# A change to a kernel

A Trainium2 kernel in Tile. Each change is traced through the code before it is run; then its result is given, and at the end why.

## The inputs

From the reference program:

~~~python
D_MODEL = 1024
BATCH = 1
SEQ = 1024
DEPTH = 2
A_WIDTH = 512
A_CONV = 3
B_WIDTH = 512
B_CONV = 31
C_HEADS = 8
C_HEAD_DIM = 64
IDX_HEADS = 8
IDX_DIM = 32
TOPK_MAX = 256
DIFF_HEADS = 4
DIFF_HEAD_DIM = 64
NUM_BUCKETS = 32
MAX_DISTANCE = 128
N_ATTN_HEADS = C_HEADS + DIFF_HEADS
N_GROUPS = 4
EXPERTS_PER_GROUP = 8
N_EXPERTS = N_GROUPS * EXPERTS_PER_GROUP
TOP_E = 2
D_EXPERT = 512
Q_BLOCK = 128
MOE_BLOCK = 128
EPS = 1e-6
N_EVEN = (DEPTH + 1) // 2
N_ODD = DEPTH // 2
AB_SIZES = (A_WIDTH, A_WIDTH, A_WIDTH, B_WIDTH, B_WIDTH)
AB_IN = 3 * A_WIDTH + 2 * B_WIDTH
C_WIDTH = C_HEADS * C_HEAD_DIM
DIFF_QK = DIFF_HEADS * 2 * DIFF_HEAD_DIM
DIFF_V = DIFF_HEADS * 2 * DIFF_HEAD_DIM
CD_SIZES = (C_WIDTH, C_WIDTH, C_WIDTH, IDX_HEADS * IDX_DIM, IDX_DIM, IDX_HEADS, DIFF_QK, DIFF_QK, DIFF_V)
CD_IN = 3 * C_WIDTH + IDX_HEADS * IDX_DIM + IDX_DIM + IDX_HEADS + 2 * DIFF_QK + DIFF_V
kernel_name = 'hybrid_conv_sparse_diff_hmoe_trunk'
~~~

The reference program's inputs, by name, type and shape:

~~~text
x: float32 [1, 1024, 1024]
c: float32 [1, 1024]
positions: int32 [1, 1024]
rel_bias: float32 [32, 12]
norm_g: float32 [2, 2, 1024]
final_norm_g: float32 [1024]
ada_w: float32 [2, 1024, 6144]
ada_b: float32 [2, 6144]
ab_w_in: float32 [1, 1024, 2560]
ab_conv_a: float32 [1, 3, 512]
ab_conv_b: float32 [1, 31, 512]
ab_conv_b_bias: float32 [1, 512]
ab_ln_g: float32 [1, 512]
ab_ln_b: float32 [1, 512]
ab_w_out: float32 [1, 1024, 1024]
cd_w_in: float32 [1, 1024, 3368]
diff_lam: float32 [1, 4, 64]
diff_norm_g: float32 [1, 128]
cd_w_out: float32 [1, 1024, 1024]
moe_wr_g: float32 [2, 1024, 4]
moe_br_g: float32 [2, 4]
moe_wr_e: float32 [2, 1024, 32]
moe_br_e: float32 [2, 32]
moe_w_gate: float32 [2, 32, 1024, 512]
moe_w_up: float32 [2, 32, 1024, 512]
moe_w_down: float32 [2, 32, 512, 1024]
~~~

## The kernel

This version passes the check below. Parts that the changes do not touch are left out, as marked.

~~~python
import math
from contextlib import ExitStack
import numpy as np
import concourse.bass as bass
import concourse.tile as tile
from concourse import mybir
from concourse.bass import ds
F32 = mybir.dt.float32
F32R = mybir.dt.float32r
BF = mybir.dt.bfloat16
I32 = mybir.dt.int32
AF = mybir.ActivationFunctionType
OP = mybir.AluOpType
AX = mybir.AxisListType
PSUM = bass.MemoryType.PSUM
DRAM = bass.MemoryType.DRAM
P = 128
D = 1024
T = 1024
NT = T // P
KT = D // P
DE = 512
NE = 32
# ... lines 24 to 30 stand in the diff
PRE = (9, 0, 0, 1, 1)
FIRST = (2, 1)
NX = 4
SA = lambda nu, i: 1
SB = lambda nu, i: int(i<6)
RS = 1.2977233423563007e-20
def rd(a, off, *dims):
    return bass.AP(tensor=a.tensor, offset=a.offset + off, ap=[list(d) for d in dims])
class Trunk:
    def mark(self, name):
        pass
    def __init__(self, tc, es, ins, out):
# ... lines 43 to 46 left out
        pool = lambda name, bufs, **kw: es.enter_context(tc.tile_pool(name=name, bufs=bufs, **kw))
# ... lines 48 to 50 left out
        self.sm = pool("sm", 2)
# ... lines 52 to 59 left out
    def ps(self, shape=(P, 512), dt=F32, name="ps"):
        return self.psp.tile(list(shape), dt, name=name, tag="ps")
    def ps2(self, name="ps2"):
        return self.psd.tile([P, 2, 512], F32, name=name, tag="ps2")
# ... lines 64 to 67 left out
    def consts(self):
        nc, c = self.nc, self.const
        self.io = io = c.tile([P, P], I32, name="io")
        nc.gpsimd.iota(io, pattern=[[1, P]], base=0, channel_multiplier=-1)
        self.ident = c.tile([P, P], F32, name="ident")
        nc.vector.tensor_scalar(self.ident, io, 0.0, None, op0=OP.is_equal)
        self.ones = c.tile([P, P], F32, name="ones")
        nc.vector.memset(self.ones, 1.0)
        self.iota_e = c.tile([P, NE], F32, name="iota_e")
        nc.gpsimd.iota(self.iota_e, pattern=[[1, NE]], base=0, channel_multiplier=0,
                       allow_small_or_imprecise_dtypes=True)
        self.iota_m = c.tile([P, NE], F32, name="iota_m")
        nc.vector.tensor_scalar(self.iota_m, self.iota_e, -1.0, float(NE - 1), op0=OP.mult, op1=OP.add)
# ... lines 81 to 92 stand in the diff
        self.col_e = self.tokf[:NE, 0:1]
        self.col_m = c.tile([NE, 1], F32, name="col_m")
        nc.vector.tensor_scalar(self.col_m, self.col_e, -1.0, float(NE - 1), op0=OP.mult, op1=OP.add)
        self.capr = c.tile([NE, NE], F32, name="capr")
        r0 = 0
        for r in range(1, NE + 1):
            if r == NE or CAPS[r] != CAPS[r0]:
                nc.vector.memset(self.capr[:, r0:r], float(CAPS[r0]))
                r0 = r
        self.spacer = c.tile([1, 1], F32, name="spacer")
        self.gd = self.dr.tile([4, D], F32, name="gd")
    def rstd_steps(self, dst, ss, n, n_el=D, eps=EPS):
        V = self.nc.vector
# ... lines 106 to 109 left out
        V.tensor_scalar(y.bitcast(I32), v.bitcast(I32), 1, 0x3fffffff, op0=OP.logical_shift_right, op1=OP.bitwise_xor)
        yield 1
        V.tensor_scalar(y, y, RS, None, op0=OP.mult)
# ... lines 113 to 126 left out
    def cond(self):
# ... lines 128 to 130 left out
        nc.scalar.activation(ct, ct, AF.Silu)
# ... lines 132 to 149 left out
    def ada_put(self, l, m, src):
        V = self.nc.vector
# ... lines 152 to 158 left out
        elif m % 3 == 0:
# ... lines 160 to 170 left out
    def ada_steps(self, jobs, ahead=2, direct=False, mid=None):
        nc = self.nc
        steps = [(l, m, h, kh) for l, m in jobs for h in range(2) for kh in range(2)]
        pend, later, turn = {}, {}, None
        def load(n):
            if n >= len(steps):
                return
            l, m, h, kh = steps[n]
# ... lines 179 to 182 left out
        def put(l, m, s, n):
# ... lines 184 to 186 left out
            def rd_():
                t = self.sm.tile([P, 4, KT], F32, name="adr", tag="adr")
                nc.gpsimd.dma_start(t, rd(self.sA, q * 4 * D, (KT, P), (D, 4), (1, KT)))
                def fin():
                    c = self.sm.tile([P, KT], F32, name="adc", tag="adc")
                    nc.vector.tensor_reduce(c, t.rearrange("p r k -> p k r"), axis=AX.X, op=OP.add)
# ... lines 193 to 201 left out
        for n, (l, m, h, kh) in enumerate(steps):
            load(n + ahead)
            wt = pend.pop(n)
# ... lines 205 to 215 left out
            if kh == 1:
                nc.scalar.activation(s[:, h * 512:(h + 1) * 512], pa, AF.Copy)
# ... lines 218 to 221 left out
                elif h == 1:
                    put(l, m, s, n)
            for f in later.pop(n, []):
# ... lines 225 to 228 left out
        for n in range(len(steps), len(steps) + 8):
            for f in later.pop(n, []):
                f()
    def gate_bcast(self, n, lo=0, width=D, part=P, tile_=None, p0=0):
        t = tile_ if tile_ is not None else self.t4([P, width], name="gb")
        self.nc.scalar.dma_start(t[p0:p0 + part], rd(self.gd, n * D + lo, (0, part), (1, width)))
        return t
    def norm_rows(self, xn, x, r):
        self.nc.scalar.activation(xn.rearrange("p (k j) -> p j k", k=KT), x.rearrange("p (j k) -> p j k", k=KT),
                                  AF.Copy, scale=r)
# ... lines 239 to 246 left out
    def moe_begin(self, l):
# ... lines 248 to 257 left out
        nc.gpsimd.memset(ini, float(PAD))
        nc.scalar.dma_start(slots.rearrange("(p b) c -> p (b c)", p=P), ini)
        rt = self.sm.tile([P, 384], F32, name="rt", tag="sc3", bufs=1)
# ... lines 261 to 267 left out
        lt = self.t4([P, D], name="lg")
        self.mo = dict(l=l, rt=rt, after=self.dr.tile([1, 1], F32, name=f"after{l}"), val=val, wr=wr, gr=wt[:2, 512:], br=br, slots=slots, xs=self.dr.tile([T, D], F32, name=f"xs{l}"),
                       xd=self.dr.tile([T, D], F32, name=f"xd{l}"),
                       lg=lt[:, 0:288].rearrange("p (i c) -> p i c", c=36), sl=lt[:2, 512:768].rearrange("p (a b) -> p a b", a=2), scr=self.t4([P, D], name="rscr"), ohs=[], sc=[])
    def moe_fold(self):
        nc, m = self.nc, self.mo
# ... lines 274 to 281 left out
    def moe_pre(self):
        nc, m = self.nc, self.mo
        m["xgs"] = [self.t4([P, D], name="xg") for _ in range(3)]
        for t in m["xgs"]:
            nc.gpsimd.memset(t, 0.0)
    def moe_gate_row(self):
        nc, m = self.nc, self.mo
        nc.scalar.dma_start(m["gr"], rd(self.gd, (2 * m["l"] + 1) * D, (512, 2), (1, 512)))
        for c, w in ((0, 64), (1, 32)):
            s = m["sl"][:, c]
            for p0 in range(0, P, w):
                nc.gpsimd.memset(s[:, p0:p0 + w], float(p0 // w % 2))
            nc.vector.tensor_scalar(s, s, self.tokf[:2, 0:1], None, op0=OP.is_equal)
    def moe_gates(self):
        nc, m = self.nc, self.mo
        t = self.w8([P, 2, D], name="G")
        self.G = t[:, 0]
        self.Gh = t[:, 1].rearrange("p (a b) -> p a b", a=2)
        for c in range(4):
            lhsT = self.ident[:2, c:c + 1].to_broadcast([2, P]) if c < 2 else m["sl"][:, c - 2]
            pg = self.ps()
            nc.tensor.matmul(pg, lhsT=lhsT, rhs=m["gr"], start=True, stop=True)
            nc.scalar.activation(t[:, c // 2, c % 2 * 512:(c % 2 + 1) * 512], pg, AF.Copy)
    def moe_tile_sq(self, i, h):
        m = self.mo
# ... lines 307 to 312 left out
    def moe_tile_r(self, i):
        m = self.mo
        ss = m.pop(("ss", i))
# ... lines 316 to 319 left out
    def moe_tile(self, i):
        m = self.mo
        xn = m.pop(("xn", i))
        self.norm_rows(xn, self.xi(i), m["r", i])
        q = self.nc.scalar if i >= FIRST[0] - 1 else self.nc.sync
        q.dma_start(m["xs"][i * P:(i + 1) * P, :], xn)
        q.dma_start(m["xd"][i * P:(i + 1) * P, 512:], self.xi(i)[:, 512:])
        if i % 2:
            self.xt[i // 2] = None
    def moe_tile_pe(self, i):
        nc, m = self.nc, self.mo
        hT = self.t4([P, KT, P], name="hTt")
        x = self.xi(i)
        for q in range(2):
            pt = self.ps((P, 4, P))
            for k in range(4):
                nc.tensor.transpose(pt[:, k, :], x[:, q * 4 + k::KT], self.ident)
            nc.scalar.activation(hT[:, q * 4:q * 4 + 4, :], pt, AF.Copy)
        m["hT", i] = hT
    def moe_tile_mm(self, i):
        nc, m = self.nc, self.mo
        hT = m.pop(("hT", i))
        pl = m["pl", i] = self.ps((P, 36))
        for k in range(KT):
            nc.tensor.matmul(pl, lhsT=hT[:, k, :], rhs=m["wr"][:, k, :], start=(k == 0), stop=(k == KT - 1))
    def moe_tile_lg(self, i):
        m = self.mo
        self.nc.vector.scalar_tensor_tensor(m["lg"][:, i, :], m.pop(("pl", i)), m["r", i], m["br"],
                                            op0=OP.mult, op1=OP.add)
    def xpose(self, xn, hT, n, a, s):
        nc = self.nc
        for q in range(2):
            pt = self.ps((P, 4, n))
            for k in range(4):
                nc.tensor.transpose(pt[:, k, :], xn[:n, (q * 4 + k) * P:(q * 4 + k + 1) * P], self.ident[:n, :n])
            for k in range(4):
                kk = q * 4 + k
                if q:
                    nc.scalar.activation(hT[:, kk, :n], pt[:, k, :], AF.Identity, bias=s[:, kk:kk + 1],
                                         scale=a[:, kk:kk + 1])
                else:
                    nc.vector.tensor_scalar(hT[:, kk, :n], pt[:, k, :], a[:, kk:kk + 1], s[:, kk:kk + 1],
                                            op0=OP.mult, op1=OP.add)
    def route_steps(self, i0, i1, c0=0):
        nc, tc, m = self.nc, self.tc, self.mo
        V = nc.vector
        n = i1 - i0
        lg = m["lg"][:, i0:i1, :]
# ... lines 368 to 377 left out
        red = lambda o, i_, op: V.tensor_reduce(o, i_, axis=AX.X, op=op)
        bc = lambda t, c: t[:, :, None].to_broadcast([P, n, c])
        lgg, lge = lg[:, :, 0:NG], lg[:, :, NG:]
# ... lines 381 to 408 left out
        V.tensor_tensor(sub, lgg, bc(gm, NG), op=OP.subtract)
# ... lines 410 to 432 left out
        V.tensor_tensor(ohs, roh[0], roh[1], op=OP.add)
        pc = self.ps((P, n, NE))
        mm = [(pc, self.tri[:, 0], ohs)]
        for t0, tl, o in m["ohs"]:
# ... lines 437 to 440 left out
        for k, (o, l_, r_) in enumerate(mm):
            nc.tensor.matmul(o, lhsT=l_, rhs=r_, start=(k == 0), stop=(k == len(mm) - 1))
        m["ohs"].append((i0, n, ohs))
        V.tensor_tensor(m2, m2, m1, op=OP.subtract)
        nc.scalar.activation(sub, sub, AF.Exp)
        nc.scalar.activation(m2, m2, AF.Exp)
        V.tensor_scalar(ev, ev, -1.0, float(NE), op0=OP.mult, op1=OP.add)
# ... lines 448 to 459 left out
        pt = sm(n)
        V.tensor_scalar(m1, m2, 1.0, None, op0=OP.add)
# ... lines 462 to 464 left out
        V.tensor_tensor(pt, pt, m1, op=OP.mult)
# ... lines 466 to 471 left out
        V.scalar_tensor_tensor(di, posk, float(NE), ev, op0=OP.mult, op1=OP.add)
        for k in range(2):
            for j in range(n):
                nc.gpsimd.memset(self.spacer, 0.0)
                st = nc.gpsimd.indirect_dma_start(
                    out=m["slots"], out_offset=bass.IndirectOffsetOnAxis(ap=di[:, k, j:j + 1], axis=0),
                    in_=val[:, j, k, :], in_offset=None)
# ... lines 479 to 481 left out
    def count(self, name):
        nc, m = self.nc, self.mo
        pc = self.ps((P, NE + 1))
        k, last = 0, sum(tl for _, tl, _ in m["ohs"]) - 1
        for _, tl, o in m["ohs"]:
            for j in range(tl):
                nc.tensor.matmul(pc[:, 0:NE], lhsT=self.tri[:, 1], rhs=o[:, j, :], start=(k == 0), stop=(k == last))
                k += 1
        k = 0
        for _, tl, o in m["ohs"]:
            for j in range(tl):
                nc.tensor.matmul(pc[:NE, NE:], lhsT=o[:, j, :], rhs=self.tri[:, 1, 0:1], start=(k == 0), stop=(k == last))
                k += 1
        return pc[:, 0:NE], pc[:NE, NE:]
    def route_first(self):
        nc, m = self.nc, self.mo
        V = nc.vector
        m["tab"] = self.t4([P, D], name="tab")
        t = m["tab"][:, 704:708 + 4 * NE]
        br, bcol, kr = t[:, 0:NE], t[:NE, 4 * NE:4 * NE + 1], t[:, NE:2 * NE]
        mx, fc = t[:, 4 * NE + 1:4 * NE + 3], t[:NE, 4 * NE + 3:4 * NE + 4]
        far = float(1 << 19)
        row, col = self.count("first")
        V.scalar_tensor_tensor(kr, row, float(NE), self.iota_m, op0=OP.mult, op1=OP.add)
        V.scalar_tensor_tensor(fc, col, float(NE), self.col_m, op0=OP.mult, op1=OP.add)
        V.tensor_reduce(mx[:, 0:1], kr, axis=AX.X, op=OP.min)
        V.tensor_scalar(br, kr, mx[:, 0:1], far, op0=OP.is_le, op1=OP.mult)
        V.tensor_tensor(br, br, kr, op=OP.add)
        V.tensor_reduce(mx[:, 1:2], br, axis=AX.X, op=OP.min)
        ef = self.sm.tile([1, 2], I32, name="ef", tag="ef", bufs=1)
# ... lines 512 to 517 left out
        V.tensor_tensor(br, br, kt, op=OP.add)
        V.tensor_scalar(bcol, fc, mx[:NE, 0:1], -far, op0=OP.is_le, op1=OP.mult)
        V.tensor_scalar(fc, fc, mx[:NE, 1:2], -far, op0=OP.is_le, op1=OP.mult)
        V.tensor_tensor(bcol, bcol, fc, op=OP.add)
        V.tensor_tensor(br, br, self.iota_m, op=OP.add)
        V.tensor_tensor(bcol, bcol, self.col_m, op=OP.add)
        m["rf"] = br, bcol, t[:, NE:2 * NE], t[:NE, 3 * NE:4 * NE], fc, mx
        m["ef"] = ef
    def route_heavy(self):
        nc, m = self.nc, self.mo
        V = nc.vector
        br, bcol, kr, R, kc, mx = m["rf"]
        far = float(1 << 19)
        row, col = self.count("heavy")
        V.scalar_tensor_tensor(kr, row, float(NE), br, op0=OP.mult, op1=OP.add)
        V.scalar_tensor_tensor(kc, col, float(NE), bcol, op0=OP.mult, op1=OP.add)
        V.tensor_reduce(mx[:, 0:1], kr, axis=AX.X, op=OP.max)
        eh = self.sm.tile([1, 1], I32, name="eh", tag="eh", bufs=1)
# ... lines 536 to 538 left out
        V.tensor_tensor(br, br, kr, op=OP.add)
        V.tensor_scalar(kc, kc, mx[:NE, 0:1], far, op0=OP.is_ge, op1=OP.mult)
        V.tensor_tensor(bcol, bcol, kc, op=OP.add)
# ... lines 542 to 544 left out
    def route_rank(self):
        nc, m = self.nc, self.mo
        V = nc.vector
        br, bcol, kr, R, kc, mx = m["rf"]
        row, col = self.count("all")
        cc = mx[:NE, 1:2]
        V.scalar_tensor_tensor(kr, row, float(NE), br, op0=OP.mult, op1=OP.add)
        V.scalar_tensor_tensor(kc, col, float(NE), bcol, op0=OP.mult, op1=OP.add)
# ... lines 553 to 556 left out
        pe = self.ps((NE, 2, NE))
        nc.tensor.matmul(pe[:, 0], lhsT=self.col_e.to_broadcast([NE, NE]), rhs=R, start=True, stop=True)
        nc.tensor.matmul(pe[:, 1], lhsT=cc.to_broadcast([NE, NE]), rhs=R, start=True, stop=True)
        eid = self.sm.tile([1, NE], I32, name="eid", tag="eid", bufs=1)
        V.tensor_copy(eid, pe[:1, 0])
        t = m["tab"][:NE, 480:480 + 2 * NE].rearrange("p (a b) -> p a b", b=NE)
        V.tensor_copy(t, pe)
        m["er"] = t
        return eid
    def lists(self):
        nc, m = self.nc, self.mo
        V = nc.vector
# ... lines 569 to 589 stand in the diff
        er = m["er"]
        e, c = er[:, 0], er[:, 1]
        t = m["tab"][:NE, 544:544 + 4 * NE].rearrange("p (a b) -> p a b", b=NE)
        ti = m["tab"][:NE, 672:672 + NE].bitcast(I32)
        nb, inc, ot, st = (t[:, j] for j in range(4))
        V.tensor_tensor(nb, c, self.capr, op=OP.subtract)
        V.tensor_scalar(ti, nb, 0.0, 127.0, op0=OP.max, op1=OP.add)
        V.tensor_scalar(ti, ti, 7, None, op0=OP.arith_shift_right)
        V.tensor_copy(nb, ti)
        V.tensor_tensor_scan(inc, self.ones[:NE, :NE], nb, 0.0, op0=OP.mult, op1=OP.add)
        V.tensor_tensor(nb, inc, nb, op=OP.subtract)
        V.tensor_scalar(ot, nb, self.col_e, None, op0=OP.is_le)
        V.scalar_tensor_tensor(ot, inc, self.col_e, ot, op0=OP.is_gt, op1=OP.mult)
# ... lines 603 to 609 stand in the diff
        yield
        po = self.ps((1, 2, NE))
        for j in range(2):
            nc.tensor.matmul(po[:, j], lhsT=c2[:, j:j + 1], rhs=self.ident[:NE, :NE], start=True, stop=True)
        oe = self.sm.tile([1, 2 * NE + 1], I32, name="oe", tag="oe", bufs=1)
        V.tensor_copy(oe[:, :2 * NE], po.rearrange("p a b -> p (a b)"))
        V.tensor_copy(oe[:, 2 * NE:], inc[:1, NE - 1:NE])
        m["oe"] = oe
    def load_expert(self, l, es):
        ws = [{} for _ in es]
        for _ in self.load_steps(l, es, ws):
            pass
        return ws
    def load_steps(self, l, es, ws):
        nc = self.nc
        G, U, W = (self.i[n] for n in ("moe_w_gate", "moe_w_up", "moe_w_down"))
        for h in range(2):
            for e, wt in zip(es, ws):
                for n, src in (("g", G), ("u", U)):
                    t = self.w8([P, 4, DE], name="w" + n)
                    nc.sync.dma_start(t, src[l, ds(e, 1)].rearrange("o (p k) c -> p (o k) c", p=P)[:, h * 4:h * 4 + 4, :])
                    wt[n, h] = t
                    yield
        for h in range(2):
            for e, wt in zip(es, ws):
                t = self.w8([P, 2, D], name="wd")
                nc.sync.dma_start(t, W[l, ds(e, 1)].rearrange("o (p k) c -> p (o k) c", p=P)[:, h * 2:h * 2 + 2, :])
                wt["d", h] = t
                yield
    def blk_x(self, l, b):
        n = b["n"]
        xT = self.t4([P, KT, P], name="xT")
        self.xpose(b["xg"], xT, n, self.cols["a", l, 1], self.cols["s", l, 1])
        b["xT"] = xT
    def blk_gu(self, b, k0, k1):
# ... lines 645 to 653 stand in the diff
                                     start=(k == 0), stop=(k == KT - 1))
        else:
            c = 64 // len(ws)
            for k in range(k0, k1):
                for j, t in enumerate("gu"):
                    for q, w in enumerate(ws):
                        o = 64 * j + c * q
                        nc.tensor.matmul(pg[o:o + c], lhsT=xT[:, k, c * q:c * q + c], rhs=w[t, k // 4][:, k % 4, :],
                                         start=(k == 0), stop=(k == KT - 1))
    def blk_act(self, b):
        nc = self.nc
        n, pg = b["n"], b.pop("ps")
        hb = self.t4([P, 2, DE], name="hb")
        pv = lambda t: t.rearrange("p (k j) -> p j k", k=4)
        nv = lambda t: t.rearrange("p (j k) -> p j k", k=4)
# ... lines 669 to 674 stand in the diff
        b["hb"] = hb
    def blk_h(self, b):
# ... lines 677 to 682 stand in the diff
            nc.tensor.transpose(pt[:, k, :], hb[p0:p0 + n, 1, k * P:(k + 1) * P], self.ident[p0:p0 + n, p0:p0 + n])
        nc.scalar.activation(hT[:, :, :n], pt, AF.Copy)
        b["hT"] = hT
    def blk_dn(self, b, xd):
# ... lines 687 to 693 stand in the diff
                for h in range(2):
                    nc.tensor.matmul(py[h], lhsT=hT[:, k, :], rhs=ws[0]["d", k // 2][:, k % 2, h * 512:(h + 1) * 512],
                                     start=(k == 0), stop=(k == 3))
            nc.vector.scalar_tensor_tensor(yt.rearrange("p (h c) -> p h c", h=2), p2, b["gate"],
                                           self.G.rearrange("p (h c) -> p h c", h=2), op0=OP.mult, op1=OP.mult)
            m = b["rows"]
            nc.gpsimd.memset(self.spacer, 0.0)
            nc.gpsimd.indirect_dma_start(
                out=xd, out_offset=bass.IndirectOffsetOnAxis(ap=b["a"][0][:m], axis=0), in_=yt[:m], in_offset=None,
                bounds_check=T - 1, oob_is_err=False, compute_op=OP.add)
        else:
            py = self.ps()
            c = 64 // len(ws)
            for k in range(4):
                for h in range(2):
                    for q, w in enumerate(ws):
                        o = c * (h + 2 * q)
                        nc.tensor.matmul(py[o:o + c], lhsT=hT[:, k, c * q:c * q + c],
                                         rhs=w["d", k // 2][:, k % 2, h * 512:(h + 1) * 512],
                                         start=(k == 0), stop=(k == 3))
            nc.vector.scalar_tensor_tensor(yt[:, :512], py, b["gate"], self.Gh[:, len(ws) - 1], op0=OP.mult, op1=OP.mult)
            for q in range(len(ws)):
                ps = slice(2 * c * q, 2 * c * q + 2 * c)
                nc.gpsimd.memset(self.spacer, 0.0)
                nc.gpsimd.indirect_dma_start(
                    out=xd.rearrange("a (h c) -> (a h) c", h=2),
                    out_offset=bass.IndirectOffsetOnAxis(ap=b["a"][q][:2 * c], axis=0), in_=yt[ps, :512], in_offset=None,
                    bounds_check=2 * T - 1, oob_is_err=False, compute_op=OP.add)
    def moe_experts(self, l, eid, tab, xd, ahead):
        nc, tc, m = self.nc, self.tc, self.mo
        xs, xgs = m["xs"], m["xgs"]
        blocks = []
        for item in ORDER:
            r = item[0]
            if len(item) == 2:
                bl = [(4, 64, 64)]
            elif r < 2:
# ... lines 731 to 736 stand in the diff
                bl = [(2, 64, CAPS[r])]
            for j, (c, n, rows) in enumerate(bl):
                blocks.append(dict(item=item, c=c, n=n, rows=rows, first=(j == 0)))
        def reg(eng, r):
# ... lines 741 to 751 stand in the diff
                t = tab[:, b["c"], ds(e, 1), :].rearrange("p o c -> p (o c)")
                nc.gpsimd.tensor_copy(li[:p], t[:p, 0:2])
                nc.gpsimd.tensor_copy(lg[p * q:p * q + p], t[p * q:p * q + p, 2:3])
                b["a"].append(li)
            sts = []
            for q, li in enumerate(b["a"]):
                if q:
                    nc.gpsimd.memset(self.spacer, 0.0)
                sts.append(nc.gpsimd.indirect_dma_start(
                    out=b["xg"][n * q:n * q + n], out_offset=None, in_=xs,
                    in_offset=bass.IndirectOffsetOnAxis(ap=li[:n, 0:1], axis=0),
                    bounds_check=T - 1, oob_is_err=False))
            if len(sts) > 1:
                tc.declare_no_dep(sts[1].ins, sts[0].ins, reason="rows differ")
            b["a"] = [li[:, 1:2] for li in b["a"]]
        self.lists2(tab)
        gather(blocks[0], 0)
        gather(blocks[1], 1)
        self.moe_gates()
# ... lines 771 to 776 stand in the diff
            xgs.append(self.t4([P, D], name="xg"))
            nc.gpsimd.memset(xgs[-1], 0.0)
        self.blk_x(l, blocks[0])
        prev = None
        cur = None
        for k, b in enumerate(blocks):
            if b["first"]:
                it = b["item"]
                if it == ORDER[0]:
                    cur = m["w0"]
                    for _ in m["ld0"]:
                        pass
                elif it == ORDER[1]:
# ... lines 790 to 792 left out
                else:
                    cur = self.load_expert(l, [reg(nc.sync, r) for r in it])
            b["w"] = cur
            if k == 0:
                for j in range(3, NX):
                    gather(blocks[j], j)
            if k + NX < len(blocks):
                gather(blocks[k + NX], k)
# ... lines 801 to 804 left out
            if prev is not None:
                self.blk_dn(prev, xd)
# ... lines 807 to 817 left out
        nc.sync.dma_start(m["after"], prev["hb"][127:128, 1, 0:1])
        res = ahead()
        self.blk_h(prev)
        self.blk_dn(prev, xd)
# ... lines 822 to 825 left out
        with tc.For_i(0, n, 1) as j:
            e = nc.sync.value_load(oe[0:1, ds(j, 1)], min_val=0, max_val=NE - 1)
            s0 = nc.sync.value_load(oe[0:1, ds(j + NE, 1)], min_val=0, max_val=T)
            lf = self.sm.tile([P, 3], F32, name="lf", tag="lf", bufs=1)
            nc.sync.dma_start(lf, sv[ds(s0, P), ds(e, 1), :].rearrange("p o c -> p (o c)"))
            lc = self.sm.tile([P, 2], I32, name="lc", tag="lc", bufs=1)
            nc.vector.tensor_copy(lc, lf[:, 0:2])
            b = dict(item=(0,), n=P, rows=P, gate=lf[:, 2:3], a=[lc[:, 1:2]])
            b["xg"] = xgs[0]
            nc.gpsimd.indirect_dma_start(
                out=xgs[0], out_offset=None, in_=xs,
                in_offset=bass.IndirectOffsetOnAxis(ap=lc[:, 0:1], axis=0),
                bounds_check=T - 1, oob_is_err=False)
# ... lines 839 to 843 left out
            self.blk_dn(b, xd)
        return res
    def moe_first(self):
        nc, m = self.nc, self.mo
# ... lines 848 to 852 left out
    def moe(self, ahead):
        m = self.mo
# ... lines 855 to 863 left out
        tab = self.lists()
        if 1:
            self.nc.sync.dma_start(m["after"], tab[0:1, 0, 0, 0:1])
            load(PRE[3], "ld0", "ld1")
        self.mark("moe exp")
        xd = m["xd"]
        res = self.moe_experts(l, eid, tab, xd, ahead)
        self.mo = None
        self.mark("combine")
        return xd, res
    def split(self, raw, hi, lo, heavy=False):
        nc = self.nc
        nc.scalar.activation(hi, raw, AF.Copy)
        (nc.gpsimd if heavy else nc.vector).tensor_tensor(lo, raw, hi.bitcast(F32), op=OP.subtract)
# ... lines 878 to 882 left out
    def load_w(self, src, off, pitch, rows, width):
        t = self.w8([P, rows, width], name="wraw")
        self.nc.sync.dma_start(t, rd(src, off, (rows * pitch, P), (pitch, rows), (1, width)))
        return t
    def split_w(self, t, rows, width):
        hi = self.w8([P, rows, width], F32R, name="whi")
        lo = self.w8([P, rows, width], F32R, name="wlo")
        self.split(t, hi, lo)
        return hi, lo
    def make_hT(self, l, half, hi, lo, on_pool=(), on_dve=()):
        nc = self.nc
        a, s = self.cols["a", l, 0], self.cols["s", l, 0]
        h = half
        ts = {}
        def parts(k):
            t = ts.pop(k, None)
            if t is None:
                return
            oh, ol = hi[k // 2][:, k % 2, h * 512:(h + 1) * 512], lo[k // 2][:, k % 2, h * 512:(h + 1) * 512]
            if k in on_pool:
                nc.gpsimd.tensor_scalar(oh, t, 1.0, 0.0, op0=OP.mult, op1=OP.add)
            else:
                nc.scalar.activation(oh, t, AF.Copy)
            nc.vector.tensor_tensor(ol, t, oh.bitcast(F32), op=OP.subtract)
        for k in range(KT):
            pt = self.ps((P, 4, P))
            for q in range(4):
                nc.tensor.transpose(pt[:, q, :], self.xi(4 * h + q)[:, k::KT], self.ident)
# ... lines 911 to 924 left out
    def conv_mixer(self):
        nc = self.nc
        V, A, PE = nc.vector, nc.scalar, nc.tensor
        W = self.i["ab_w_in"]
# ... lines 929 to 933 left out
        def load(n):
            if n < len(order):
                nm, p = order[n]
                if nm == "gv":
                    t = raws[n] = self.w8([P, 8, 256], name="wraw")
                    for j, c0 in enumerate((col["glu"], col["val"])):
# ... lines 940 to 955 left out
        for h in range(2):
            for k in range(KT):
                pt = self.ps((P, 4, P))
                for q in range(4):
                    PE.transpose(pt[:, q, :], self.xi(4 * h + q)[:, k::KT], self.ident)
                pf = pt.rearrange("p q t -> p (q t)")
                o = xnT[k // 2][:, k % 2, h * 512:(h + 1) * 512]
                if k % 2:
                    A.activation(o, pf, AF.Copy)
# ... lines 965 to 967 left out
        pv = self.ps((P, 2, P))
        PE.transpose(pv[:, 0, :124], vec[:124, 0], self.ident[:124, :124])
        PE.transpose(pv[:, 1, :24], vec[:24, 1], self.ident[:24, :24])
        V.tensor_copy(self.c0[:, 384:508], pv[:, 0, :124])
        V.tensor_copy(self.c0[:, 508:532], pv[:, 1, :24])
        self.xt = None
        for n, _ in enumerate(first):
            if n == 6:
                nxt = self.split_w(raws.pop(0), 8, 256)
        self.mark("d0 hT")
# ... lines 978 to 997 left out
        cb, lg, lb = (self.c0[:, 520 + 4 * j:524 + 4 * j] for j in range(3))
# ... lines 999 to 1009 left out
        def lnorm(h):
            hs = slice(h * 512, (h + 1) * 512)
            p2 = self.ps2()
            pm, pvr = p2[:, 0], p2[:, 1]
# ... lines 1014 to 1042 left out
            for b in range(4):
                V.tensor_tensor(u[b][:, hs], u[b][:, hs], rr, op=OP.mult)
                A.activation(u[b][:, hs], u[b][:, hs], AF.Silu, bias=lb[:, b:b + 1], scale=lg[:, b:b + 1])
                yield 0.7
        def drain(t):
            while fill and t > 0:
                d = next(fill[0], None)
                if d is None:
                    fill.pop(0)
# ... lines 1052 to 1054 left out
        for n, (nm, p) in enumerate(order):
# ... lines 1056 to 1062 left out
            for j in range(4):
# ... lines 1064 to 1069 left out
                if True:
# ... lines 1071 to 1085 left out
                    elif nm == "gv":
# ... lines 1087 to 1148 left out
    def out_begin(self, W, small=False):
        ws = self.ows = {}
        todo = [(1, 0), (1, 1), (0, 0), (0, 1)]
        raw = [self.out_raw(W, 0, *todo[0])]
        for n, (q, r) in enumerate(todo):
# ... lines 1154 to 1156 left out
            if small and q:
                hi, lo = self.t4([P, 2, 512], F32R, name="whi4"), self.t4([P, 2, 512], F32R, name="wlo4")
                rs = slice(0, 2)
            else:
                if r == 0:
                    hi, lo = self.w8([P, 4, 512], F32R, name="whi"), self.w8([P, 4, 512], F32R, name="wlo")
# ... lines 1163 to 1165 left out
    def out_proj(self, ys, W, gate):
        nc, V = self.nc, self.nc.vector
        ws = self.ows
        def prep(h, q):
            hi = lo = None
            for r in range(2):
                t = self.out_raw(W, h, q, r)
                if h and q:
                    hi, lo = self.t4([P, 2, 512], F32R, name="whi4"), self.t4([P, 2, 512], F32R, name="wlo4")
                    ws[h, 2 * q + r] = hi, lo
                    self.split(t, hi, lo, heavy=True)
                else:
                    if r == 0:
                        hi, lo = self.w8([P, 4, 512], F32R, name="whi"), self.w8([P, 4, 512], F32R, name="wlo")
# ... lines 1180 to 1182 left out
        def steps(n):
# ... lines 1184 to 1261 left out
        last = self.route_steps(i, NT, 400)
# ... lines 1263 to 1266 left out
        nc, V = self.nc, self.nc.vector
# ... lines 1268 to 1278 left out
        V.tensor_scalar(self.lam, self.lam, self.lam0, None, op0=OP.add)
# ... lines 1280 to 1287 left out
    def attn_any(self, ys, xd):
        nc, tc = self.nc, self.tc
        V, A, PE = nc.vector, nc.scalar, nc.tensor
        W = self.i["cd_w_in"]
# ... lines 1292 to 1295 left out
        hT = [self.w8([P, 2, T], name="ahT") for _ in range(4)]
# ... lines 1297 to 1338 left out
        with tc.For_i(0, T, P) as j0:
# ... lines 1340 to 1343 left out
            pq = col("pq", I32)
# ... lines 1345 to 1407 left out
            def softmax(r, q0, k0, bias, mask):
# ... lines 1409 to 1412 left out
                L = t4("L")
# ... lines 1414 to 1433 left out
            def pv(L, c0, n):
                vt = self.t4([P, NT, n], name="vt")
                nc.sync.dma_start(vt, tV.rearrange("(i p) c -> p i c", p=P)[:, :, c0:c0 + n])
                po = self.ps()
                for g in range(2):
                    pt = self.ps((P, 4, P))
                    for k in range(4):
                        PE.transpose(pt[:, k, :], L[:, (4 * g + k) * P:(4 * g + k + 1) * P], self.ident)
                    lt = self.t4([P, 4, P], name="lt")
                    V.tensor_copy(lt, pt)
                    for k in range(4):
                        PE.matmul(po[:, :n], lhsT=lt[:, k, :], rhs=vt[:, 4 * g + k, :], start=(g + k == 0),
                                  stop=(g == 1 and k == 3))
                return po
            r1, r2 = col("r1"), col("r2")
            for h in range(8):
                L = softmax(r1, 64 * h, 512 + 64 * h, bias_of(h), mC)
# ... lines 1451 to 1484 left out
    def near_table(self):
# ... lines 1486 to 1489 left out
        last = self.sm.tile([12, 1], F32, name="rbl", tag="rbl", bufs=1)
# ... lines 1491 to 1509 left out
    def qk_proj(self, hhi, hlo, jobs, store):
        nc = self.nc
        V, A = nc.vector, nc.scalar
# ... lines 1513 to 1565 left out
    def idx_proj(self, hhi, hlo, raw):
        nc = self.nc
        V, A, G = nc.vector, nc.scalar, nc.gpsimd
        def prep(t, n):
            hi, lo = self.t4([P, KT, n], F32R, name="wih"), self.t4([P, KT, n], F32R, name="wil")
# ... lines 1571 to 1594 left out
        for lo_, n in ((512, 512), (256, 256)):
            for c in range(2):
                pp = group(w[1 + c], P, lo_, n)
                if pw is None:
# ... lines 1599 to 1602 left out
                    ws = self.sm.tile([P, NT, 8], F32, name="wsg", tag="wsg", bufs=1)
# ... lines 1604 to 1617 left out
    def v_proj(self, hhi, hlo, vd, ws):
# ... lines 1619 to 1626 left out
        def prep(q):
            hi, lo = self.w8([P, KT, 256], F32R, name="whi"), self.w8([P, KT, 256], F32R, name="wlo")
# ... lines 1629 to 1654 left out
    def score_steps(self, QI, KI, wa, ws, sc):
        nc = self.nc
        V, A, G = nc.vector, nc.scalar, nc.gpsimd
# ... lines 1658 to 1682 left out
    def select_steps(self, sc, mC, flag):
        nc = self.nc
        V, A = nc.vector, nc.scalar
# ... lines 1686 to 1688 left out
        sm = lambda name, n=6, dt=F32: self.sm.tile([P, n], dt, name="z" + name, tag="z" + name, bufs=1)
# ... lines 1690 to 1701 left out
        pos, zer, lo, hi, t = sm("pos"), sm("zer"), sm("lo"), sm("hi"), sm("t")
        V.tensor_scalar(pos, cg, 256.0, None, op0=OP.is_ge)
        V.tensor_scalar(zer, c0, 256.0, None, op0=OP.is_ge)
        V.tensor_tensor(zer, zer, pos, op=OP.subtract)
        V.tensor_scalar(hi, hi0, 1.0001, 1.0e-30, op0=OP.mult, op1=OP.add)
        V.tensor_tensor(hi, hi, pos, op=OP.mult)
        V.tensor_scalar(t, pos, -1.0, 1.0, op0=OP.mult, op1=OP.add)
        V.tensor_tensor(lo, lo0, t, op=OP.mult)
        V.scalar_tensor_tensor(lo, pos, 1.0e-30, lo, op0=OP.mult, op1=OP.add)
        S = 11
# ... lines 1712 to 1752 left out
        V.tensor_tensor(o8, o8, m8, op=OP.mult)
        V.tensor_reduce(t, o8, axis=AX.X, op=OP.add)
        nz = sm("nz")
        V.tensor_scalar(nz, zer, -1.0, 1.0, op0=OP.mult, op1=OP.add)
        V.tensor_tensor(t, t, nz, op=OP.mult)
        V.tensor_tensor(o8, m8, b3(t), op=OP.is_gt)
        V.tensor_reduce(g, o8, axis=AX.X, op=OP.add)
        need = sm("need")
        V.tensor_scalar(ch, ch, 1.0, None, op0=OP.add)
        V.tensor_tensor(need, ch, g, op=OP.subtract)
        V.tensor_tensor(need, need, nz, op=OP.mult)
        V.tensor_scalar(cg, cg, -1.0, 256.0, op0=OP.mult, op1=OP.add)
        V.tensor_tensor(cg, cg, zer, op=OP.mult)
        V.tensor_tensor(need, need, cg, op=OP.add)
# ... lines 1767 to 1782 left out
        V.tensor_scalar(vs, vs, 256.0, None, op0=OP.not_equal)
        V.tensor_reduce(flag, vs, axis=AX.X, op=OP.add)
    def attn_fast(self, vd, yT, mC, store, gen, sel, flag):
        nc = self.nc
        V, A, PE, G = nc.vector, nc.scalar, nc.tensor, nc.gpsimd
# ... lines 1788 to 1817 left out
        def expo(u, m):
# ... lines 1819 to 1823 left out
            tab = d["near"][:, m if kind == "c" else 0, 256 - nw:]
            if kind == "c" and i >= 2:
                tab = cbs[i][m]
# ... lines 1827 to 1900 left out
        def put(r, y, t):
            hi, lo = t.bitcast(F32R), y.bitcast(F32R)
# ... lines 1903 to 1952 left out
        def collect():
            for _ in gen:
                pass
            pq = self.ps()
# ... lines 1957 to 1985 left out
        for u in units + [None, None, None]:
# ... lines 1987 to 2019 left out
            p1, p2 = u, p1
# ... lines 2021 to 2023 left out
    def attn_consts(self):
        nc = self.nc
        V = nc.vector
# ... lines 2027 to 2032 left out
        lam, self.ntab = self.lam_consts(), self.near_table()
# ... lines 2034 to 2045 left out
        V.tensor_scalar(pf, pf, 0.0, None, op0=OP.not_equal)
        last = self.last
        V.tensor_scalar(last, self.tokf[:, 0:1], float(P - 1), None, op0=OP.not_equal)
        V.tensor_tensor(pf[:, 7:8], pf[:, 7:8], last, op=OP.mult)
        V.tensor_reduce(self.steps, pf, axis=AX.X, op=OP.add)
        self.cmask = self.const.tile([P, P], F32, name="cmask")
        V.tensor_scalar(self.cmask, self.io, 0.0, -3.0e38, op0=OP.is_gt, op1=OP.mult)
    def attn_ahead(self):
        ws = []
# ... lines 2055 to 2059 left out
    def attn_layer(self, xd, ws):
        nc, tc = self.nc, self.tc
        V, A = nc.vector, nc.scalar
# ... lines 2063 to 2155 left out
    def build(self):
# ... lines 2157 to 2165 left out
        xd, fg = self.moe(final_ahead)
# ... lines 2167 to 2169 left out
        of = {i: (g, j) for g, t in enumerate(groups) for j, i in enumerate(t)}
# ... lines 2171 to 2231 left out
~~~

## The check

Each version is built for the chip and then run in the instruction-level simulator with its race detector on. The run must end, and the outputs must be finite and agree with the reference within bounds. A version can fail by a data race, a semaphore race, a deadlock, NaN or inf, wrong values, a read of memory that it has not written, or a refusal by the build. The simulator fills memory that was never written with NaN and refuses most reads of bytes that still belong to an earlier tile. Tile gives a tile its slot at its first write; tiles of one tag take their slots in the order in which the code first writes them, while other ready work may be reordered; a deadlock over slots is found when the kernel is built. The race detector takes semaphore waits and drains, with what follows from them, as order. Queue order serves between TensorE's matmuls and transposes, except in the row-tile case below; on another engine it does not order a compute instruction's write after an earlier compute instruction's read, whatever the distance. It also counts as data races, when nothing orders them, two engines on one PSUM bank and 32-partition quadrant, reads included; two matmuls from different row tiles of one tiling mode into one bank and quadrant; and two Pool instructions in which different Q7 cores both read or both write the same 16 partitions, the cores being counted from each operand's start partition. A wait on an engine's compute instruction covers its earlier compute instructions. Most reads of SBUF or PSUM bytes last written under another tensor's name are refused, padding included.

## Change 1, to the kernel above

~~~diff
--- before.py
+++ after.py
@@ -24,7 +24,7 @@
 NG = 4
 EG = 8
 EPS = 1e-6
-CAPS = [256] * 2 + [192] * 3 + [128] * 3 + [120, 112, 104, 96, 96, 80, 80] + [64] * 11 + [32] * 6
+CAPS = [256] * 2 + [192] * 3 + [128] * 3 + [96] * 7 + [64] * 11 + [32] * 6
 ORDER = [(30, 31), (0,), (15,), (7,), (20,), (21,), (14,), (4,), (24,), (16,), (12,), (22,), (2,), (8,), (6,), (19,), (25,), (9,), (3,), (28, 29), (1,), (11,), (10,), (23,), (5,), (13,), (17,), (26, 27), (18,)]
 NOV = 24
 PAD = 1 << 20
@@ -81,12 +81,13 @@
         self.desc = c.tile([P, NE], F32, name="desc")
         nc.vector.tensor_scalar(self.desc, self.iota_e, -1.0, float(NE), op0=OP.mult, op1=OP.add)
         self.misc = c.tile([P, 8], F32, name="misc")
-        self.half, self.half2, self.dng, self.lam, self.lamn, self.last, self.steps = (
-            self.misc[:, k:k + 1] for k in range(7))
+        self.half, self.half2, self.dng, self.lam, self.lamn, self.last, self.steps, self.quart = (
+            self.misc[:, k:k + 1] for k in range(8))
         nc.vector.memset(self.half[:64], 0.0)
         nc.vector.memset(self.half[64:], 1.0)
         for q in range(4):
             nc.vector.memset(self.half2[32 * q:32 * q + 32], float(q % 2))
+            nc.vector.memset(self.quart[32 * q:32 * q + 32], float(q))
         self.tokf = c.tile([P, NT], F32, name="tokf")
         nc.gpsimd.iota(self.tokf, pattern=[[P, NT]], base=0, channel_multiplier=1,
                        allow_small_or_imprecise_dtypes=True)
@@ -569,21 +570,31 @@
         tab = m["tab"][:, 0:480].rearrange("p (b e c) -> p b e c", b=5, c=3)
         tv = tab.rearrange("p b e c -> p b (e c)")
         nc.scalar.dma_start(tv[:, 0:2], m["slots"].rearrange("(b p e) c -> p b (e c)", p=P, e=NE)[:, 0:2])
-        pt = self.ps((P, 3, 3 * NE))
+        pt = self.ps((P, 4, 3 * NE))
         for b in range(2):
             for h in range(2):
                 nc.tensor.matmul(pt[64 * h:64 * h + 64, b], lhsT=self.ident[:, 0:64], rhs=tv[:, b], start=True, stop=True)
         for h in range(4):
             nc.tensor.matmul(pt[32 * h:32 * h + 32, 2], lhsT=self.ident[:, 0:32], rhs=tv[:, 0], start=True, stop=True)
+            nc.tensor.matmul(pt[32 * h:32 * h + 32, 3], lhsT=self.ident[:, 64:96], rhs=tv[:, 0], start=True, stop=True)
         m["pt"] = pt
         return tab
     def lists2(self, tab):
         m = self.mo
         V = self.nc.vector
         pt = m["pt"].rearrange("p b (e c) -> p b e c", c=3)
-        V.tensor_copy(tab[:, 2:], pt)
+        V.tensor_copy(tab[:, 2:], pt[:, :3])
         V.tensor_scalar(tab[:, 2:4, :, 1], pt[:, :2, :, 1], 2.0, self.half, op0=OP.mult, op1=OP.add)
         V.tensor_scalar(tab[:, 4, :, 1], pt[:, 2, :, 1], 2.0, self.half2, op0=OP.mult, op1=OP.add)
+    def lists3(self, tab):
+        m, V = self.mo, self.nc.vector
+        pt = m.pop("pt").rearrange("p b (e c) -> p b e c", c=3)
+        t = m["t5"] = m["tab"][:, 704:704 + 2 * NE].rearrange("p (e c) -> p e c", c=2)
+        V.tensor_scalar(t[:, :, 0], pt[:, 3, :, 1], 4.0, self.quart, op0=OP.mult, op1=OP.add)
+        V.tensor_copy(t[:, :, 1], pt[:, 3, :, 2])
+        self.Gq = m["tab"][:, 768:]
+        for q in range(4):
+            self.gate_bcast(2 * m["l"] + 1, lo=256 * q, width=256, part=32, tile_=self.Gq, p0=32 * q)
     def overflow(self):
         nc, m = self.nc, self.mo
         V = nc.vector
@@ -603,7 +614,7 @@
         V.scalar_tensor_tensor(st, nb, -128.0, self.capr, op0=OP.mult, op1=OP.add)
         V.tensor_tensor(st, st, ot, op=OP.mult)
         V.tensor_tensor(e, e, ot, op=OP.mult)
-        c2 = m["tab"][:NE, 704:706]
+        c2 = nb[:, 0:2]
         V.tensor_reduce(c2[:, 0:1], e, axis=AX.X, op=OP.add)
         V.tensor_reduce(c2[:, 1:2], st, axis=AX.X, op=OP.add)
         V.scalar_tensor_tensor(c2[:, 1:2], self.col_e, 128.0, c2[:, 1:2], op0=OP.mult, op1=OP.add)
@@ -645,9 +656,23 @@
         nc = self.nc
         n, ws, xT = b["n"], b["w"], b["xT"]
         if k0 == 0:
-            b["ps"] = self.ps2() if n == P else self.ps()
+            b["ps"] = self.ps2() if n > 64 else self.ps()
         pg = b["ps"]
-        if n == P:
+        if n == 96:
+            w = ws[0]
+            for k in range(k0, k1):
+                for j, t in enumerate("gu"):
+                    nc.tensor.matmul(pg[64 * j:64 * j + 64, 0], lhsT=xT[:, k, :64], rhs=w[t, k // 4][:, k % 4, :],
+                                     start=(k == 0), stop=(k == KT - 1))
+            if k1 % 4 == 0:
+                for k in range(k1 - 4, k1):
+                    for j, t in enumerate("gu"):
+                        r = w[t, k // 4][:, k % 4, :].rearrange("p (c k) -> p k c", k=4)
+                        for a in (0, 1):
+                            o = 64 * (1 - j) + 32 * a
+                            nc.tensor.matmul(pg[o:o + 32, 1, :256], lhsT=xT[:, k, 64:96], rhs=r[:, 2 * a:2 * a + 2],
+                                             start=(k == 0), stop=(k == KT - 1))
+        elif n == P:
             for k in range(k0, k1):
                 for j, t in enumerate("gu"):
                     nc.tensor.matmul(pg[:, j], lhsT=xT[:, k, :], rhs=ws[0][t, k // 4][:, k % 4, :],
@@ -669,6 +694,11 @@
         if n == P:
             nc.scalar.activation(hb[:, 0, :], pg[:, 0], AF.Silu)
             nc.vector.tensor_tensor(pv(hb[:, 1, :]), nv(hb[:, 0, :]), nv(pg[:, 1]), op=OP.mult)
+        elif n == 96:
+            nc.scalar.activation(hb[64:, 0, :], pg[:64, 0], AF.Silu)
+            nc.vector.tensor_tensor(pv(hb[64:, 1, :]), nv(hb[64:, 0, :]), nv(pg[64:, 0]), op=OP.mult)
+            nc.scalar.activation(hb[:64, 0, :256], pg[64:, 1, :256], AF.Silu)
+            nc.vector.tensor_tensor(hb[:64, 1, :256], hb[:64, 0, :256], pg[:64, 1, :256], op=OP.mult)
         else:
             nc.scalar.activation(hb[64:, 0, :], pg[:64], AF.Silu)
             nc.vector.tensor_tensor(pv(hb[64:, 1, :]), nv(hb[64:, 0, :]), nv(pg[64:]), op=OP.mult)
@@ -677,6 +707,15 @@
         nc = self.nc
         n, hb = b["n"], b["hb"]
         hT = self.t4([P, 4, P], name="hT")
+        if n == 96:
+            pt = self.ps((P, 6, 64))
+            for k in range(4):
+                nc.tensor.transpose(pt[:, k, :], hb[64:, 1, k * P:(k + 1) * P], self.ident[64:, 64:])
+            for k in range(2):
+                nc.tensor.transpose(pt[:, 4 + k, :], hb[:64, 1, k * P:(k + 1) * P], self.ident[:64, :64])
+            b["hT"] = hT.rearrange("p a b -> p (a b)")[:, :384].rearrange("p (a b) -> p a b", b=64)
+            nc.scalar.activation(b["hT"], pt, AF.Copy)
+            return
         pt = self.ps((P, 4, n))
         p0 = 0 if n == P else 64
         for k in range(4):
@@ -687,7 +726,27 @@
         nc, tc = self.nc, self.tc
         n, ws, hT = b["n"], b["w"], b["hT"]
         yt = self.t4([P, D], name="yt")
-        if n == P:
+        if n == 96:
+            p2, w = self.ps2(), ws[0]
+            for k in range(4):
+                for h in range(2):
+                    nc.tensor.matmul(p2[64 * h:64 * h + 64, 0], lhsT=hT[:, k, :],
+                                     rhs=w["d", k // 2][:, k % 2, h * 512:(h + 1) * 512], start=(k == 0), stop=(k == 3))
+            for k in range(4):
+                for q in range(4):
+                    nc.tensor.matmul(p2[32 * q:32 * q + 32, 1, :256],
+                                     lhsT=hT[:, 4 + k % 2, 32 * (k // 2):32 * (k // 2) + 32],
+                                     rhs=w["d", k // 2][:, k % 2, q * 256:(q + 1) * 256], start=(k == 0), stop=(k == 3))
+            g = b["gate"]
+            for j, (c, G) in enumerate(((512, self.Gh[:, 0]), (256, self.Gq))):
+                y = yt[:, 512 * j:512 * j + c]
+                nc.vector.scalar_tensor_tensor(y, p2[:, j, :c], g[:, j:j + 1], G, op0=OP.mult, op1=OP.mult)
+                nc.gpsimd.memset(self.spacer, 0.0)
+                nc.gpsimd.indirect_dma_start(
+                    out=xd.rearrange("a (h c) -> (a h) c", c=c),
+                    out_offset=bass.IndirectOffsetOnAxis(ap=b["a"][j], axis=0), in_=y, in_offset=None,
+                    bounds_check=D // c * T - 1, oob_is_err=False, compute_op=OP.add)
+        elif n == P:
             p2 = self.ps2()
             py = [p2[:, 0], p2[:, 1]]
             for k in range(4):
@@ -731,6 +790,8 @@
                 bl = [(0, P, P), (1, P, P)]
             elif CAPS[r] > P:
                 bl = [(0, P, P), (3, 64, CAPS[r] - P)]
+            elif CAPS[r] == 96:
+                bl = [(5, 96, 96)]
             elif CAPS[r] > 64:
                 bl = [(0, P, CAPS[r])]
             else:
@@ -741,11 +802,27 @@
             return eng.value_load(eid[0:1, r:r + 1], min_val=0, max_val=NE - 1)
         def gather(b, k):
             it = b["item"]
-            lg = b["gate"] = self.sm.tile([P, 1], F32, name="lgt", tag="lgt", bufs=NX + 2)
+            lg = b["gate"] = self.sm.tile([P, 2], F32, name="lgt", tag="lgt", bufs=NX + 2)
             b["xg"] = xgs[k % NX]
             b["a"] = []
             n, p = (b["rows"], P) if len(it) == 1 else (32, 64)
             lt = self.sm.tile([P, 2, 2], I32, name="li", tag="li", bufs=NX + 3)
+            if n == 96:
+                e = ds(reg(nc.gpsimd, it[0]), 1)
+                t0, t2, t5 = (t[:, e, :].rearrange("p o c -> p (o c)") for t in (tab[:, 0], tab[:, 2], m["t5"]))
+                li = lt.rearrange("p a b -> p (a b)")
+                nc.gpsimd.tensor_copy(li[:, 0:1], t0[:, 0:1])
+                nc.gpsimd.tensor_copy(li[:, 1:2], t2[:, 1:2])
+                nc.gpsimd.tensor_copy(li[:, 2:3], t5[:, 0:1])
+                nc.gpsimd.tensor_copy(lg[:, 0:1], t2[:, 2:3])
+                nc.gpsimd.tensor_copy(lg[:, 1:2], t5[:, 1:2])
+                nc.gpsimd.indirect_dma_start(
+                    out=b["xg"][:n], out_offset=None, in_=xs,
+                    in_offset=bass.IndirectOffsetOnAxis(ap=li[:n, 0:1], axis=0),
+                    bounds_check=T - 1, oob_is_err=False)
+                b["a"] = [li[:, 1:2], li[:, 2:3]]
+                return
+            b["gate"] = lg = lg[:, 0:1]
             for q, r in enumerate(it):
                 li = lt[:, q]
                 e = reg(nc.gpsimd, r)
@@ -771,6 +848,7 @@
         if PRE[4]:
             nc.sync.dma_start(m["after"], xgs[0][0:1, 0:1])
         gather(blocks[2], 2)
+        self.lists3(tab)
         for n in ("wr", "lg", "sl", "gr", "scr"):
             m.pop(n)
         while len(xgs) < NX:
~~~

### Trace

1. The diff, hunk by hunk.
- `CAPS`: ranks 8 to 14 become 96.
- `consts`: `self.quart` is column 7 of `misc` [P, 8], four 32-partition memsets.
- `lists`: `pt` grows to (P, 4, 96), with four more matmuls into `pt[.., 3]`.
- `lists2` copies `pt[:, :3]`; new `lists3` writes `t5` = `tab[:, 704:768]` and `Gq` = `tab[:, 768:]` by four DMAs.
- `overflow`: `c2` moves from `tab[:NE, 704:706]` to `nb[:, 0:2]`.
- `blk_gu`, `blk_act`, `blk_h`, `blk_dn`: new `n == 96` branches on tags `ps2` and `ps`.
- `moe_experts`: block `(5, 96, 96)`; `lg` becomes [P, 2]; a new gather branch; `lists3` is called after `gather(blocks[2], 2)`.

2. `CAPS` count: 2+3+3+7+11+6 = 32 = `NE`. The lower caps feed `capr`, so surplus rows go to `overflow`; the bound `NOV` = 24 is used in lines left out.

3. `lists`. 4×96×4 = 1536 bytes, inside one 2 KiB bank. Every matmul has `start=True, stop=True`, so nothing accumulates and cleared bits lose no data. `ident[:, 64:96]` starts at partition 0 with K = 128, the same row tile as its neighbours. It selects slots 64 to 95 into each quadrant, so `pt[:, 3]` is written on all 128 partitions before `lists3` reads it.

4. `lists3`: do columns 704 to 1023 of `tab` hold anything live? `route_first` takes `m["tab"][:, 704:708 + 4 * NE]` = 704:836 for `br`, `kr`, `R`, `fc`, `mx`. The last printed reader is `route_rank`, which must come before the experts because it returns `eid`. `cc` lies at 833:834 and is copied through `pe` into `er` at 480:544. `overflow` uses 480:704, and its old `c2` at 704:706 has been moved away. `nb` is last read at `V.scalar_tensor_tensor(st, nb, -128.0, ...)`, before the reduces write `c2`; `inc`, read later for `oe`, is a different slice. The four DMAs cover partitions 0 to 127 and columns 768 to 1023, from `gd` row `2*l+1`, the row that `moe_gate_row` reads.

5. Does a 96-block read `m["t5"]` before it exists? With `ORDER`, blocks 0 to 11 are (30,31), 0, 0, 15, 7, 20, 21, 14, 4, 4, 24, 16. Blocks 0, 1 and 2 are gathered before `lists3` and none has n = 96. The first 96-block is index 7, gathered at k = 3, after `lists3`. Holding `pt` across `moe_gates` keeps one `ps` slot while four `pg` tiles rotate; `lists3` needs no `ps` slot itself, and the pool size is left out.

6. Gather for n = 96. `li` columns 0, 1, 2 and both `lg` columns are written on 128 partitions by Pool copies whose input and output both start at partition 0, so each core keeps its own 16 partitions. The indirect DMA reads `li[:96, 0:1]`. Scatter j = 0 uses index 2·row+half against bound 2047; j = 1 uses 4·row+quart against `D // c * T - 1` = 4095. Padding gives 4·2^20+q, exact in fp32 and out of bounds, so it is dropped.

7. `blk_gu`, n = 96. Bank 0 of `pg`: gate on partitions 0:64, up on 64:128, separate quadrants, with `start` at k = 0 each. Bank 1: j = 0 gives o = 64 and 96, j = 1 gives o = 0 and 32, so four groups occupy four quadrants. All `lhsT` operands start at partition 0 with K = 128, one row tile. The bank 1 groups run when `k1 % 4 == 0`; the calls that set k0 and k1 are left out.

8. `blk_act`, n = 96. `hb[64:, 0, :]` and `hb[64:, 1, :]` are fully written; `hb[:64, 0, :256]` and `hb[:64, 1, :256]` are written for partitions 0 to 63. Each `tensor_tensor` has one SBUF and one PSUM input. The index layout matches: `r` element (k', c) is hidden unit 4c+k', so `hb[32a+t, 1, kk*128+c]` is unit 4c+2a+kk.

9. `blk_h`, n = 96. `pt = self.ps((P, 6, 64))` is 6×64×4 = 1536 bytes, one tile, one bank. The transposes by hand:
- k = 0..3: `hb[64:, 1, k * P:(k + 1) * P]` with `self.ident[64:, 64:]`. The operands start at SBUF partition 64 with 64 rows, and the output is `pt[:, k, :]`, partitions 0 to 127, bytes 0 to 1023.
- k = 0..1: `hb[:64, 1, ...]` with `self.ident[:64, :64]`. The operands start at partition 0 with 64 rows, and the output is `pt[:, 4 + k, :]`, partitions 0 to 127, bytes 1024 to 1535.

The Trainium skill's "TensorE: Matmul & The Clock Gate" states that a transpose is a matmul and that the row of the tile position is the start partition of the operands. The first four therefore run in row tile 64 and the last two in row tile 0, both with 64 rows and 128 output partitions, so in one tiling mode.

10. Is anything ordering `pt[:, 3]` against `pt[:, 4]`? They are neighbours on TensorE with no instruction between them. They write disjoint columns, and neither reads what the other writes. The second waits only for VectorE's write of `hb[:64, 1, :256]`, which depends on the gate/up matmuls and ScalarE, not on these transposes. Tile gives these two TensorE instructions queue order only, which the race detector does not accept across row tiles of one tiling mode in one bank and quadrant. The Trainium skill's "PSUM — Partial Sum Buffer" states that different row tiles must not access one bank at once, and that two such writes into one bank and quadrant raise a collision. All four quadrants are shared here. The old branch uses a single `p0` per `pt`, so it never mixes row tiles. This is a PSUM bank conflict, counted as a data race, first met at block 7 (rank 14) of layer 0.

11. `blk_dn`, n = 96. `hT` view [P, 6, 64] is fully written by the copy. Bank 0 uses two 64-partition groups, bank 1 four quadrant groups, all with K = 128. For `w["d", k // 2][:, k % 2]`, unit 4p+k, the `lhsT` is `hT[:, 4 + k % 2, 32 * (k // 2):...]`, unit 4c+2(k//2)+k%2 = 4c+k, which agrees. `Gq` partition group q holds output columns 256q onward, matching `rhs` slice q. The two accumulating scatters both write `xd`, so Tile orders them, as no `declare_no_dep` is added.

12. Weighing. The conflict of step 10 stands in the printed lines and occurs on every schedule, in each of the seven 96-blocks per layer. The open points, the slot held by `pt` in step 5 and `NOV` in step 2, rest on omitted lines and show no fault in print; new SBUF use is a few bytes. A wrong value would only appear at the end of the run. The forecast is a data race at the fifth transpose of `blk_h` in the first 96-block.

Verdict before the run: it fails with a data race (chance of passing: 7 in 100).

### Result

The version failed with a data race.

~~~text
PsumBankConflict: PSUM bank conflict (core 0): PE WRITE(ps_4493) and the earlier PE WRITE(ps_4493) both use PSUM bank 3, partitions 0-31, and nothing orders them: the earlier instruction is PE instruction #2248 and engine PE is only synchronized with PE instructions through #2240. PSUM collision: two Tensor Engine matmuls from different row tiles (stationary operands at SBUF partitions 64 and 0, tiling mode 64x128) write the same PSUM bank quadrant (partitions 0-127 and 0-127) without ordering. The PE array runs different row tiles of one tiling mode concurrently; on trn2 this is NRT error 1004 (PSUM_COLLISION) at 4 or more fp32 columns per matmul and silently wrong sums at 1-2 columns.
Prior Instruction I-4497 :  PE Matmult out=[dt.float32@ps_4493_set+192:[[384, 128], [1, 64]]] in=[dt.float32@ident_79_set+8256:[[128, 64], [1, 64]], dt.float32@hb_4428_set+66432:[[1024, 64], [1, 128]]] start_tensor_calc=True stop_tensor_calc=True is_transpose=True tile_size=(64, 128) tile_position=(64, 0) 
Current Instruction I-4498 :  PE Matmult wait:S[DVE_49]>=697 out=[dt.float32@ps_4493_set+256:[[384, 128], [1, 64]]] in=[dt.float32@ident_79_set:[[128, 64], [1, 64]], dt.float32@hb_4428_set+512:[[1024, 64], [1, 128]]] start_tensor_calc=True stop_tensor_calc=True is_transpose=True tile_size=(64, 128) tile_position=(0, 0) 
~~~

## Trying a fix

Step 10 found this fault: `ps_4493`, bank 3, takes I-4497 at `tile_position=(64, 0)`, then I-4498 at (0, 0), while PE is synchronized only through #2240. A repair needs one PSUM tile per row tile; no other printed branch mixes row tiles in a bank.

~~~diff
--- before.py
+++ after.py
@@ -709,11 +709,11 @@
         hT = self.t4([P, 4, P], name="hT")
         if n == 96:
-            pt = self.ps((P, 6, 64))
-            for k in range(4):
-                nc.tensor.transpose(pt[:, k, :], hb[64:, 1, k * P:(k + 1) * P], self.ident[64:, 64:])
-            for k in range(2):
-                nc.tensor.transpose(pt[:, 4 + k, :], hb[:64, 1, k * P:(k + 1) * P], self.ident[:64, :64])
-            b["hT"] = hT.rearrange("p a b -> p (a b)")[:, :384].rearrange("p (a b) -> p a b", b=64)
-            nc.scalar.activation(b["hT"], pt, AF.Copy)
+            hT = b["hT"] = hT.rearrange("p a b -> p (a b)")[:, :384].rearrange("p (a b) -> p a b", b=64)
+            for p0, c0, m in ((64, 0, 4), (0, 4, 2)):
+                pt = self.ps((P, m, 64))
+                for k in range(m):
+                    nc.tensor.transpose(pt[:, k, :], hb[p0:p0 + 64, 1, k * P:(k + 1) * P],
+                                        self.ident[p0:p0 + 64, p0:p0 + 64])
+                nc.scalar.activation(hT[:, c0:c0 + m, :], pt, AF.Copy)
             return
         pt = self.ps((P, 4, n))
~~~

Each row tile now writes its own `ps` tile. Two live tiles never share a bank, and a reused slot waits for the ScalarE copy. The copies fill columns 0:4 and 4:6 of the same `hT` view. The new cost is one more `ps` slot per 96-block, but the first tile is evacuated before the second in program order, so a slot deadlock is unlikely. Later faults in `blk_dn`, the scatters or `overflow` could still show. Chance of passing: 84 in 100.

The patched version passed the check.

The run confirms that one tile per row tile clears the check; the patched version was not run on a chip. The patch cures the fault and keeps every new branch of the change. The words "needs one PSUM tile per row tile" above are too strict: a wait that orders the second row tile's writes after the first's would also meet the rule. The patch gives up the single ScalarE copy for two and takes a second `ps` tile per 96-block. The pool size is left out, so the pass shows only that the slots suffice here.

## Why change 1 failed

The rule comes from the message and from the Trainium skill's "PSUM — Partial Sum Buffer", which agree: different row tiles of one tiling mode may not write one bank and quadrant at once, and queue order does not prevent it.

A chip would be harmed too: the page reports error 1004 at four or more fp32 columns, and each transpose writes 64 (not run on a chip).

The trace in hindsight. Steps 9 and 10 decided it. One detail of step 4 is false: `mx` is `tab` columns 833:835, so `cc = mx[:NE, 1:2]` lies at 834:835, not 833:834. It is still inside 704:836, so the step's conclusion is unchanged. Steps 2, 4, 5 and 7 rested partly on left-out lines: the use of `NOV`, other users of `tab` columns 704 to 1023, the `ps` pool size, and the k0 and k1 calls. The patched version keeps those lines, so the held `pt` slot, the overflow bound and the reuse of `tab` do no harm in the simulator for these inputs. The message does not name the block, so block 7 of layer 0 is likely but unconfirmed. The trace named no second fault, and the run of the patched version showed none.

To carry over. When a change puts transposes or matmuls into one PSUM tile, compare the start partitions of their operands. Where two row tiles of one tiling mode would write the same bank and quadrant, give each its own PSUM tile or order the writes with a wait, because TensorE queue order does not keep them apart.
